# A change to a kernel

A Trainium2 kernel in raw Bass. Each change is traced through the code before it is run; then its result is given, and at the end why.

## The inputs

From the reference program:

~~~python
D_MODEL = 1024
BATCH = 1
SEQ = 128
DEPTH = 2
DEC_BATCH = 1
DEC_SEQ = 512
PAST_LEN = 128
GRID_W = 64
ROPE_THETA = 10000.0
Q_BLOCK = 128
EPS = 1e-6
HEAD_DIM = 64
CHUNK = 128
A_GROUPS = 8
A_GROUP_DIM = 64
A_WIDTH = A_GROUPS * A_GROUP_DIM
B_HEADS = 8
B_KV_HEADS = 2
B_GROUP = B_HEADS // B_KV_HEADS
B_WIDTH = B_HEADS * HEAD_DIM
EV_IN = 2 * A_WIDTH + B_WIDTH + 2 * B_KV_HEADS * HEAD_DIM
EV_SPLITS = (A_WIDTH, 2 * A_WIDTH, 2 * A_WIDTH + B_WIDTH, 2 * A_WIDTH + B_WIDTH + B_KV_HEADS * HEAD_DIM)
EV_OUT = A_WIDTH + B_WIDTH
C_HEADS = 8
C_NOPE = 64
C_ROPE = 32
C_V = 64
C_Q_LORA = 256
C_KV_LORA = 128
C_WIDTH = C_HEADS * C_V
D_WIDTH = 512
D_CONV = 3
OD_IN = C_Q_LORA + C_KV_LORA + C_ROPE + 3 * D_WIDTH
OD_SPLITS = (C_Q_LORA, C_Q_LORA + C_KV_LORA, C_Q_LORA + C_KV_LORA + C_ROPE,
             C_Q_LORA + C_KV_LORA + C_ROPE + D_WIDTH, C_Q_LORA + C_KV_LORA + C_ROPE + 2 * D_WIDTH)
OD_OUT = C_WIDTH + D_WIDTH
N_EXPERTS = 16
EXPERT_FF = 512
~~~

The reference program's inputs, by name, type and shape:

~~~text
x_prompt: float32 [1, 128, 1024]
x_sample: float32 [1, 512, 1024]
c: float32 [1, 1024]
cache_attn_k: float32 [1, 1, 2, 128, 64]
cache_attn_v: float32 [1, 1, 2, 128, 64]
cache_mla_ckv: float32 [1, 1, 128, 128]
cache_mla_krope: float32 [1, 1, 128, 32]
c_ctx: float32 [1024]
w_mod: float32 [2, 1024, 6144]
b_mod: float32 [2, 6144]
norm1: float32 [2, 1024]
norm2: float32 [2, 1024]
ev_w_in: float32 [1, 1024, 1792]
ev_q_norm: float32 [1, 64]
ev_k_norm: float32 [1, 64]
ev_w_s: float32 [1, 8, 128, 128]
ev_b_s: float32 [1, 8, 128]
ev_w_out: float32 [1, 1024, 1024]
od_w_in: float32 [1, 1024, 1952]
od_q_a_norm: float32 [1, 256]
od_kv_a_norm: float32 [1, 128]
od_w_uq: float32 [1, 256, 768]
od_w_ukv: float32 [1, 128, 1024]
od_conv_w: float32 [1, 3, 512]
od_w_out: float32 [1, 1024, 1024]
moe_router: float32 [2, 1024, 16]
moe_w_gate: float32 [2, 16, 1024, 512]
moe_w_up: float32 [2, 16, 1024, 512]
moe_w_down: float32 [2, 16, 512, 1024]
final_norm: float32 [1024]
~~~

## The kernel

This version passes the check below. Parts that the changes do not touch are left out, as marked.

~~~python
from contextlib import ExitStack
import numpy as np
import concourse.bass as bass
from concourse import mybir
F32 = mybir.dt.float32
F32R = mybir.dt.float32r
U32 = mybir.dt.uint32
ALU = mybir.AluOpType
ACT = mybir.ActivationFunctionType
AX = mybir.AxisListType
P = 128
D = 1024
KD = D // P
NL, NC = 512, 128
T = NL + NC
HT = T // 2
NT = T // P
LAYERS = 2
# ... lines 19 to 23 left out
QL, KVL, ROPE, NOPE = 256, 128, 32, 64
QKC = NOPE + ROPE
KEYS = P + T
E = 16
CAP_L, CAP_C = 2 * NL // E, 2 * NC // E
CAP = CAP_L + CAP_C
# ... lines 30 to 32 left out
MODC = 512
MODS = 6 * D // MODC
# ... lines 35 to 53 left out
    return STEPS[i] is None or STEPS[i][1] == NL // P - 1
def context_place(j):
# ... lines 56 to 64 stand in the diff
    def __init__(self):
        self.full, self.freed, self.reader, self.banks, self.order = {}, {}, {}, {}, []
        self.count = {"act": 0, "dve": 0}
        self.ring = 0
    def add(self, name, banks, reader, in_order=True):
        assert name not in self.full, name
        self.order.append(name)
        self.full[name] = len(self.order)
        self.reader[name], self.banks[name] = reader, banks
        if in_order:
            self.frees(name)
    def frees(self, name):
        self.count[self.reader[name]] += 1
        self.freed[name] = self.count[self.reader[name]]
    def one(self, name, reader, banks=1):
        b = self.ring % 8
        if banks == 2:
            b = (b + b % 2) % 8
        self.add(name, list(range(b, b + banks)), reader)
        self.ring = b + banks
# ... lines 85 to 93 left out
def plan_psum():
    p = PsumPlan()
    one = p.one
    def mod(at):
        chunks = MOD_AT[at]
        for n, c in enumerate(chunks):
            one(("mod rows", c), "act")
            if n:
                one(("mod turned", c - 1), "dve")
        if chunks:
            one(("mod turned", chunks[-1]), "dve")
# ... lines 105 to 117 left out
    for L in range(LAYERS):
# ... lines 119 to 168 left out
        for n in range(len(STEPS) + LAG[L] + 1):
# ... lines 170 to 175 left out
            if 0 <= n - LAG[L] < len(STEPS):
                for b in range(len(turned_banks(n - LAG[L]))):
                    p.add((L, "T", n - LAG[L], b), [4 + b], "act")
            i = n - LAG[L] - 1
            if i >= 0 and last_of_round(i):
# ... lines 181 to 201 stand in the diff
        one((L, "moe", "ctx0"), "dve"), one((L, "moe", "ctx1"), "dve")
        for k in range(KD):
            one((L, "moe", k), "dve")
    return p
def plan_weights(a):
# ... lines 207 to 213 left out
    def rows(w):
        return w.rearrange("(k p) n -> p k n", p=P)
    after = {"va": lambda m: ("va", m, 2), "kv": lambda m: "v", "ckv": lambda m: "kr", "cq": lambda m: ("cq", 1)}
    def mod(at):
        for c in MOD_AT[at]:
            L, j = divmod(c, MODS)
            for half in range(2):
                piece(("mod", c, half), rows(a["w_mod"][L])[:, 4 * half:4 * half + 4, MODC * j:MODC * (j + 1)], False,
                      ("mod_used", c + 1) if half == 0 else ("mod rows", c))
    mod("start")
    for L in range(LAYERS):
# ... lines 225 to 227 left out
        for kind, at in IN[L]:
            m = seen[kind] = seen.get(kind, -1) + 1
            width = KVL + ROPE if kind == "ckv" else 256
            used = after[kind](m) if kind in after else (kind, 2 * m + 1)
            piece((kind, m), rows(a["ev_w_in" if L == 0 else "od_w_in"][0])[:, :, at:at + width], True, used)
        def out(m):
            piece((L, "out", m), rows(a["ev_w_out" if L == 0 else "od_w_out"][0])[:, :, 256 * m:256 * m + 256], True, (L, "out", 2 * m + 1))
        if L == 0:
            out(0), out(1), mod("qk"), mod("first scores"), out(2), out(3)
        else:
            out(0), out(1), mod("cq")
# ... lines 239 to 245 stand in the diff
    return stream, {x["key"]: x for x in stream}, {x["q"]: x for x in stream if x["split"]}
PIECES = {"g0": -2, "g1": -1, "u0": 0, "u1": 1, "d0": 8, "d1": 9}
def lin(e, mul, add):
    if isinstance(e, int):
        return mul * e + add
# ... lines 251 to 254 left out
def first(e):
    return e if isinstance(e, int) else e[1]
def piece_number(e, what, add=0):
# ... lines 258 to 262 left out
def trunk(nc, a, out):
    plan = plan_psum()
    stream, piece, split_piece = plan_weights(a)
    with ExitStack() as ctx:
        def sb(name, n, dt=F32, rows=P):
            return ctx.enter_context(nc.sbuf_tensor(name, [rows, n], dt))
        def sem(name):
            return ctx.enter_context(nc.semaphore(name))
        xT_ = sb("xT", KD * T)
# ... lines 272 to 277 left out
        cs = sb("cs", 2 * NL)
# ... lines 279 to 282 left out
        mod_ = sb("mod", LAYERS * 48 * 2)
# ... lines 284 to 291 left out
        gate_dram = nc.dram_tensor("gate_dram", (KD, 2, P), F32).ap()
# ... lines 293 to 297 left out
        ident, ones_d, blk64 = cst[:, C_ID:C_ID + P], cst[:, C_ONED:C_ONED + P], cst[:, C_BLK:C_BLK + P]
# ... lines 299 to 304 left out
        mod = mod_[:, :].rearrange("p (l j k g) -> p l j k g", l=LAYERS, j=6, k=KD)
        mod_blocks = mod_[:, :].rearrange("p (c g) -> p c g", g=2)
        def mod_blocks_of(L, j):
            at = 2 * KD * (6 * L + j)
            return mod_[:, at:at + 2 * KD]
# ... lines 310 to 335 left out
        cq = v3(arena, 7040, 2, T)
# ... lines 337 to 349 left out
        soft = {0: arena[:, 13440:13504], 1: arena[:, 11776:11840]}
# ... lines 351 to 358 left out
        aff, aff_e = v3(arena, 8224, NT, E), v3(arena, 8304, NT, E)
# ... lines 360 to 364 left out
        gates = arena[0:CAP, 7408:7408 + E]
        slots = arena[0:CAP, 7424:7424 + E].bitcast(U32)
        x_hi, x_lo = v3(h_hi_, 0, KD, CAP), v3(h_lo_, 0, KD, CAP)
        t_hi, t_lo = v3(h_hi_, 640, KF, CAP), v3(h_lo_, 640, KF, CAP)
        xtok = v3(arena, 7552, NT, D)
# ... lines 370 to 376 stand in the diff
        psum_full = sem("psum_full")
        freed = {"act": sem("freed_act"), "dve": sem("freed_dve")}
        stage_in = [sem(f"stage_in{s}") for s in range(SLOTS)]
        hi_ready, lo_ready, mod_used, moe_used = (sem(n) for n in ("hi_ready", "lo_ready", "mod_used", "moe_used"))
        silu_ready, silu_exp = sem("silu_ready"), sem("silu_exp")
        pick_ready, cs_in, attn_w_in, cache_v_in, ukv_in = (sem(n) for n in ("pick_ready", "cs_in", "attn_w_in", "cache_v_in", "ukv_in"))
        router_hi, router_lo = sem("router_hi_ready"), sem("router_lo_ready")
        log_done, root_done = sem("log_done"), sem("root_done")
        sq_ready, sq_used, sq_added, h_scaled, h_summed, h_hi_ready, h_lo_ready = (
            sem(n) for n in ("sq_ready", "sq_used", "sq_added", "h_scaled", "h_summed", "h_hi_ready", "h_lo_ready"))
        proj_norm, head_root_ready = sem("proj_norm"), sem("head_root_ready")
        roped = sem("roped")
        k_swapped, perm_ready = sem("k_swapped"), sem("perm_ready")
        cat_hi, cat_lo = sem("cat_hi"), sem("cat_lo")
        o_hi = sem("o_hi")
        new_out = sem("new_out")
# ... lines 393 to 399 stand in the diff
        x_added, x_squared, mean_ready, y_done, y_out = (sem(n) for n in ("x_added", "x_squared", "mean_ready", "y_done", "y_out"))
        gathered = [sem(f"gathered{s}") for s in range(AHEAD)]
        rows_full, rows_hi, rows_lo, silu_done, hid_ready, hidT_full, hidT_hi, hidT_lo, y_ready = (
            sem(n) for n in ("rows_full", "rows_hi", "rows_lo", "silu_done", "hid_ready", "hidT_full", "hidT_hi", "hidT_lo", "y_ready"))
        hid_step = sem("hid_step")
        scattered, acc_in = sem("scattered"), sem("acc_in")
        dve_step = sem("dve_step")
        def filled(eng, name):
            eng.wait_ge(psum_full, plan.full[name])
        def emptied(eng, name):
            eng.wait_ge(freed[plan.reader[name]], plan.freed[name])
        def bank(name, i=0):
            return psum[:, plan.banks[name][i], :]
        def pair(name, rows=P, n=T):
# ... lines 414 to 418 left out
        def halves(name, rows=P):
# ... lines 420 to 459 left out
        def _(sp):
# ... lines 461 to 513 left out
            sp.wait_ge(scattered, 16 * E * LAYERS)
            for t in range(NT):
                sp.dma_start(acc_out[t], acc_dram[LAYERS - 1][P * t:P * t + P, :]).then_inc(acc_out_in[t], 16)
# ... lines 517 to 520 left out
            sp.wait_ge(y_out, 16 * NT)
        @block.gpsimd
        def _(pool):
            def add_squares(L, which):
                for k in range(1, KD - 1):
                    pool.wait_ge(sq_ready, SQUARES[L, which] + k + 1)
                    if k >= 2:
                        pool.wait_ge(sq_added, (KD - 2) * (2 * L + which) + k - 1)
                    nc.gpsimd.tensor_tensor(rstd, rstd, sq[k % 2], ALU.add).then_inc(sq_added, 1)
# ... lines 530 to 542 left out
            pool.dma_start(cs[:, :], a["rope_even"]).then_inc(cs_in, 16)
            pool.dma_start(vtok_e[:, 0, :].rearrange("p (g d) -> p g d", g=KV),
                           a["cache_attn_v"][0, 0].rearrange("g s d -> s g d")).then_inc(cache_v_in, 16)
            def clear(L):
                pool.dma_start(acc_dram[L].rearrange("(p t) (b n) -> p (t b) n", p=P, b=2),
                               zeros.rearrange("p (o n) -> p o n", o=1).to_broadcast([P, 2 * NT, D // 2])).then_inc(zero_out, 16)
            for L in range(LAYERS):
                if L == 0:
# ... lines 551 to 554 left out
                    pool.dma_start(out["new_v"][0, 0].rearrange("g s d -> s g d"),
                                   vtok_e[:, 5, :].rearrange("p (g d) -> p g d", g=KV)).then_inc(new_out, 16)
                    emptied(pool, "new k")
                    pool.dma_start(out["new_k"][0, 0].rearrange("g s d -> s g d"),
                                   small[:, P:2 * P].rearrange("p (g d) -> p g d", g=KV)).then_inc(new_out, 16)
# ... lines 560 to 563 left out
                else:
                    add_squares(1, 0)
                    emptied(pool, (0, "moe", KD - 1))
                    for r in range(4):
                        pool.dma_start(cs[32 * r:32 * r + 32, :], a["rope_odd"]).then_inc(cs_in, 16)
                    pool.wait_ge(new_out, 32)
# ... lines 570 to 583 left out
                    pool.dma_start(w_uk.rearrange("p (h c) -> p h c", h=HEADS), ukv[:, :, 0:NOPE]).then_inc(ukv_in, 16)
                    pool.dma_start(w_uv.rearrange("p (h c) -> p h c", h=HEADS), ukv[:, :, NOPE:NOPE + HD]).then_inc(ukv_in, 16)
# ... lines 586 to 601 stand in the diff
                    pool.wait_ge(h_out[s], 16 * (L + 1))
                def gather(e):
# ... lines 604 to 607 left out
                def scatter(e):
                    pool.wait_ge(y_ready, E * L + e + 1)
                    if e == 0 and L == LAYERS - 1:
                        pool.wait_ge(x_stored, 16 * NT)
                    if e + L:
                        pool.wait_ge(scattered, 16 * (E * L + e))
                    pool.indirect_dma_start(acc_dram[L], bass.IndirectOffsetOnAxis(slots[:, e:e + 1], 0), ysb[e % 2], None,
# ... lines 615 to 620 stand in the diff
                    scatter(e)
                pool.wait_ge(scattered, 16 * E * (L + 1))
                if L < LAYERS - 1:
                    pool.dma_start(xtok, acc_dram[L].rearrange("(t p) d -> p t d", p=P)).then_inc(acc_in, 16)
            pool.wait_ge(new_out, 16 * 4)
        @block.tensor
        def _(pe):
            squared, added = [0], [0]
            def begin(name):
                for other in plan.before(name):
                    emptied(pe, other)
# ... lines 632 to 674 left out
            def modulation(at):
                chunks = MOD_AT[at]
                for n, c in enumerate(chunks):
                    mod_rows(c)
                    if n:
                        turn_mod(c - 1)
                if chunks:
                    turn_mod(chunks[-1])
            def mod_rows(c):
                begin(("mod rows", c))
                for half in range(2):
                    pc = piece[("mod", c, half)]
                    w = slot(pc).rearrange("p (k n) -> p k n", k=4)
                    pe.wait_ge(stage_in[pc["p"] % SLOTS], arrived(pc["p"]))
                    for k in range(4):
                        ins = mm(bank(("mod rows", c))[32 * k:32 * k + 32, :], sP[:, 4 * half + k, :], w[:, k, :], half == 0, half == 1)
                    ins.then_inc(psum_full if half else mod_used, 1)
            def turn_mod(c):
                emptied(pe, ("mod rows", c))
                begin(("mod turned", c))
                for b in range(MODC // P):
                    ins = pe.transpose(bank(("mod turned", c))[:, P * b:P * b + P], mrow[:, P * b:P * b + P], ident)
                ins.then_inc(psum_full, 1)
# ... lines 698 to 742 left out
            pe.transpose(bank("cols")[:, 0:R_END], small[0:R_END, 0:P], ident[0:R_END, 0:R_END]).then_inc(psum_full, 1)
# ... lines 744 to 754 left out
            for L in range(LAYERS):
# ... lines 756 to 839 left out
                else:
# ... lines 841 to 887 left out
                    pe.transpose(bank("new ckv")[:, 0:P], ckv[:, P + NL:KEYS], ident).then_inc(psum_full, 1)
                    begin("new kr")
                    pe.transpose(bank("new kr")[:, 0:ROPE], kr[0:ROPE, P + NL:KEYS], ident[0:ROPE, 0:ROPE]).then_inc(psum_full, 1)
# ... lines 891 to 899 left out
                def scores(i):
# ... lines 901 to 958 left out
                for n in range(len(STEPS) + LAG[L] + 1):
                    if n < len(STEPS):
                        if L == 1 and n == 1:
                            pe.wait_ge(roped, 8)
# ... lines 963 to 969 left out
                    if L == 1 and n == LAG[L] + 1:
                        emptied(pe, ("vp", NT))
                    if n - LAG[L] - 1 >= 0:
                        values(n - LAG[L] - 1)
                pe.wait_ge(cat_lo, L + 1)
# ... lines 975 to 984 stand in the diff
                for k in range(KD):
                    h_tile(h0 + KD + k + 1)
                    c = slice(E * (KD * L + k), E * (KD * L + k) + E)
                    for half in range(2):
# ... lines 989 to 994 stand in the diff
                begin(name)
# ... lines 996 to 1002 stand in the diff
                    ins = pe.transpose(bank((L, "aff"))[0:E, P * t:P * t + P], aff[:, t, :], ident)
# ... lines 1004 to 1037 stand in the diff
                def turn_rows(e):
                    s = e % AHEAD
# ... lines 1040 to 1057 left out
                def gate(e):
# ... lines 1059 to 1105 left out
        def _(act):
            squares_used, logs = [0], [0]
            def freeing(ins):
                ins.then_inc(freed["act"], 1)
            def evacuate(name, dst, src, **kw):
                filled(act, name)
                freeing(nc.scalar.activation(dst, src, ACT.Copy, **kw))
            def split(key):
# ... lines 1114 to 1117 left out
                if key == ("ckv", 0):
                    (hi, src), (hi4, src4) = spread_key(w_hi, pc)
                    nc.scalar.activation(hi, src, ACT.Copy)
                    nc.scalar.activation(hi4, src4, ACT.Copy).then_inc(hi_ready, 1)
                    return
                nc.scalar.activation(split_slot(w_hi, pc["q"], pc["n"]), slot(pc), ACT.Copy).then_inc(hi_ready, 1)
            def squares_for_pool(L, which, before):
                for k in range(KD):
                    if k == 0 and before is not None:
                        filled(act, before)
                    if k >= 3:
                        act.wait_ge(sq_added, (KD - 2) * (2 * L + which) + k - 2)
                    emptied(act, x_last(L, which, k))
                    nc.scalar.activation(rstd if k == 0 else sq[k % 2], xT[:, k, :], ACT.Square).then_inc(sq_ready, 1)
            def root_of(L, which):
                emptied(act, (L, "norm", which))
                nc.scalar.activation(rstd, var, ACT.Ln).then_inc(log_done, 1)
                logs[0] += 1
                act.wait_ge(log_done, logs[0])
                nc.scalar.activation(rstd, rstd, ACT.Exp, scale=-0.5).then_inc(root_done, 1)
            def shifted(L, which):
                if which == 0:
                    for k in range(KD):
                        act.wait_ge(h_scaled, KD * 2 * L + k + 1)
                        for g, grp in enumerate(GROUPS):
                            ins = nc.scalar.activation(h_hi[:, k, grp], hf[k % 2][:, grp], ACT.Identity,
                                                       bias=mod[:, L, 0, k, g:g + 1])
                        ins.then_inc(h_hi_ready, 1)
                    return
                for k in range(KD + 1):
                    if k < KD:
# ... lines 1149 to 1151 left out
                        for g, grp in enumerate(GROUPS):
                            ins = nc.scalar.activation(h_sum[k][:, grp], hf[k % 2][:, grp], ACT.Identity,
                                                       bias=mod[:, L, 3, k, g:g + 1])
                        ins.then_inc(h_summed, 1)
# ... lines 1156 to 1163 stand in the diff
                        filled(act, ("mod turned", c - 1))
                    evacuate(("mod rows", c), mrow[:, :], bank(("mod rows", c)))
# ... lines 1166 to 1191 left out
            for L in range(LAYERS):
# ... lines 1193 to 1202 left out
                if L == 0:
                    act.wait_ge(router_in, 32)
                    nc.scalar.activation(rt_hi[:, :], arena[:, 12672:12928], ACT.Copy).then_inc(router_hi, 1)
# ... lines 1206 to 1241 left out
                    nc.scalar.activation(h_hi_[:, 0:4 * T], gated[:, :, :].rearrange("p m n -> p (m n)"), ACT.Copy).then_inc(cat_hi, 1)
                    act.wait_ge(roped, 1)
                    emptied(act, "cache k")
                    nc.scalar.activation(kX[64:128, :], kT[0:64, :], ACT.Copy).then_inc(k_swapped, 1)
                    nc.scalar.activation(kX[0:64, :], kT[64:128, :], ACT.Copy).then_inc(k_swapped, 1)
                    modulation("qk")
                else:
# ... lines 1249 to 1254 left out
                    nc.scalar.activation(sq[0], cq[:, 0, :], ACT.Square).then_inc(sq_ready, 1)
                    nc.scalar.activation(sq[1], cq[:, 1, :], ACT.Square).then_inc(sq_ready, 1)
# ... lines 1257 to 1265 left out
                    for name, squared, root in (("cq norm", sq[1], rstd), ("ckv norm", sq[0], rstd_kv)):
                        emptied(act, name)
                        nc.scalar.activation(root, squared, ACT.Ln).then_inc(log_done, 1)
                        logs[0] += 1
                    for n, root in enumerate((rstd, rstd_kv)):
                        act.wait_ge(log_done, logs[0] - 1 + n)
                        nc.scalar.activation(root, root, ACT.Exp, scale=-0.5).then_inc(root_done, 1)
# ... lines 1273 to 1281 left out
                    nc.scalar.activation(h_hi_[:, 4 * T:8 * T], yT[:, :, :].rearrange("p m n -> p (m n)"), ACT.Copy).then_inc(cat_hi, 1)
# ... lines 1283 to 1299 left out
                def exponent(i):
# ... lines 1301 to 1304 left out
                    for a in range(2):
                        act.wait_ge(s_max, 2 * (len(STEPS) * L + i) + a + 1)
                        src = pair_at((L, "S", i), 2 * a)
                        if STEPS[i] is None:
                            for j in range(PAIRS):
                                n = PAIRS * a + j
                                at = 512 * (j // 2) + P * (j % 2)
                                ins = nc.scalar.activation(p[:, P * n:P * n + P], src[:, at:at + P], ACT.Exp,
                                                           bias=soft[L][:, 24 + n:25 + n], accum_out=soft[L][:, 32 + n:33 + n])
                        else:
                            ins = nc.scalar.activation(p[:, LKEYS * a:LKEYS * a + LKEYS], src[:, 0:LKEYS], ACT.Exp,
                                                       bias=largest(i, a), accum_out=total(i, a))
                    freeing(ins)
                def turned(i):
# ... lines 1319 to 1322 left out
                def head_out(i):
# ... lines 1324 to 1332 left out
                    nc.scalar.activation(dst, src, ACT.Copy).then_inc(o_hi, 1)
                for n in range(len(STEPS) + LAG[L] + 2):
# ... lines 1335 to 1338 left out
                    if L == 0 and n < len(MOD_AT["first scores"]):
                        modulation("first scores", slice(n, n + 1))
                    if 0 <= n - LAG[L] < len(STEPS):
                        turned(n - LAG[L])
                    if n == (7, 4)[L]:
# ... lines 1344 to 1361 stand in the diff
                    evacuate((L, "h", t), htok[t % 4].rearrange("t (k q) -> t k q", k=KD),
                             pair((L, "h", t), n=D).rearrange("t (q k) -> t k q", k=KD))
# ... lines 1364 to 1377 stand in the diff
                    m, m0 = piece_number(e, what), piece_number(first(e), what)
                    p0, q0 = moe_p[L] + m0, moe_q[L] + m0
                    act.wait_ge(stage_in[p0 % SLOTS], arrived(p0))
# ... lines 1381 to 1400 stand in the diff
                        .then_inc(rows_hi, 1)
                def hidden_split(e):
                    act.wait_ge(hidT_full, lin(e, 1, n0 + 1))
                    nc.scalar.activation(t_hi.rearrange("p f n -> p (f n)"), psum[:, 2, 0:KF * CAP], ACT.Copy).then_inc(hidT_hi, 1)
                def gate_silu(e):
                    act.wait_ge(moe_used, piece_number(e, "u1", 6 * n0 + 1))
                    nc.scalar.activation(sig, psum[0:CAP, 4 + first(e) % 2, :], ACT.Silu).then_inc(silu_done, 1)
# ... lines 1408 to 1459 left out
        def _(dve):
            step_count, roots = [0], [0]
            def then(ins):
                step_count[0] += 1
                ins.then_inc(dve_step, 1)
                dve.wait_ge(dve_step, step_count[0])
            def freeing(ins):
                ins.then_inc(freed["dve"], 1)
# ... lines 1468 to 1477 left out
                rest(split_slot(w_lo, pc["q"], pc["n"]), slot(pc), split_slot(w_hi, pc["q"], pc["n"])).then_inc(lo_ready, 1)
            def newton(x, root):
# ... lines 1480 to 1494 stand in the diff
                                                             rstd[:, grp], ALU.mult, ALU.mult)
                    ins.then_inc(h_scaled, 1)
                if which == 0:
                    for k in range(KD + 1):
                        if k < KD:
                            scaled(k)
                        if k >= 1:
                            j = k - 1
                            dve.wait_ge(h_hi_ready, KD * 2 * L + j + 1)
                            for g, grp in enumerate(GROUPS):
                                ins = nc.vector.scalar_tensor_tensor(h_lo[:, j, grp], hf[j % 2][:, grp], mod[:, L, 0, j, g:g + 1],
                                                                     h_hi[:, j, grp].bitcast(F32), ALU.add, ALU.subtract)
                            ins.then_inc(h_lo_ready, 1)
# ... lines 1508 to 1515 stand in the diff
                            dve.wait_ge(h_summed, KD * L + k - 1)
                        scaled(k)
# ... lines 1518 to 1525 stand in the diff
                    filled(dve, name)
                    for m in range(4):
# ... lines 1528 to 1536 left out
            def turned_mod(c):
                nb = MODC // P
                name = ("mod turned", c)
                filled(dve, name)
                new = mod_blocks[:, nb * c:nb * c + nb, :]
                groups = bank(name).rearrange("p (b k r) -> p b r k", b=nb, k=4)[:, :, 0:2, :]
# ... lines 1543 to 1549 stand in the diff
                    for g in range(2):
                        ins = nc.vector.scalar_tensor_tensor(amul[:, L, which, :, g], mod[:, L, 1 + 3 * which, :, g], 1.0,
                                                             cols[:, r + KD * L:r + KD * L + KD], ALU.add, ALU.mult)
                    then(ins)
            def modulation(at, part=slice(None)):
                for c in MOD_AT[at][part]:
                    turned_mod(c)
# ... lines 1557 to 1580 left out
            for L in range(LAYERS):
# ... lines 1582 to 1587 left out
                if L == 0:
# ... lines 1589 to 1600 left out
                    def gate(m):
# ... lines 1602 to 1612 left out
                    nc.vector.scalar_tensor_tensor(head_root, head_var, 1.5, head_root, ALU.add, ALU.mult).then_inc(head_root_ready, 1)
# ... lines 1614 to 1624 left out
                    for n, m in enumerate(QK_ORDER):
                        filled(dve, ("qk rot", m))
                        if n > 0:
                            dve.wait_ge(roped, n)
# ... lines 1629 to 1631 left out
                        nc.vector.tensor_tensor(x, x, tmp[0], ALU.add).then_inc(roped, 1)
# ... lines 1633 to 1635 left out
                else:
# ... lines 1637 to 1659 left out
                    def rotate(name, x):
# ... lines 1661 to 1663 left out
                        nc.vector.tensor_tensor(x, x, tmp[1], ALU.add).then_inc(roped, 1)
# ... lines 1665 to 1695 left out
                    for r in range(2):
                        dve.wait_ge(roped, 6 + r)
# ... lines 1698 to 1769 left out
                norm(L, 1)
                name = (L, "logits turned")
                filled(dve, name)
# ... lines 1773 to 1785 stand in the diff
                    c8 = slice(8 * r, 8 * r + 8)
                    then(nc.vector.max(vals[rows, c8], from_))
                    then(nc.vector.max_index(idx[rows, c8], vals[rows, c8], from_))
                    if r < CAP_L // 8 - 1:
                        then(nc.vector.match_replace(from_, vals[rows, c8], from_, -1.0))
                    if r == CAP_C // 8 - 1:
                        ctx_idx = idxf[CTX_ROW:RANKED, 0:CAP_C]
# ... lines 1793 to 1798 stand in the diff
                    m0 = piece_number(first(e), what)
                    dve.wait_ge(hi_ready, piece_number(e, what, moe_q[L] + 1))
                    s = PIECE * ((moe_p[L] + m0) % SLOTS)
                    rest(split_slot(w_lo, moe_q[L] + m0), stage[:, s:s + PIECE], split_slot(w_hi, moe_q[L] + m0)).then_inc(lo_ready, 1)
# ... lines 1803 to 1806 left out
                def hidden_split(e):
                    dve.wait_ge(hidT_hi, lin(e, 1, n0 + 1))
                    rest(t_lo.rearrange("p f n -> p (f n)"), psum[:, 2, 0:KF * CAP], t_hi.rearrange("p f n -> p (f n)")).then_inc(hidT_lo, 1)
                def hidden(e):
                    dve.wait_ge(silu_done, lin(e, 1, n0 + 1))
                    nc.vector.tensor_tensor(hid, psum[0:CAP, 3, :], sig, ALU.mult).then_inc(hid_ready, 1)
                def rows_out(e):
# ... lines 1814 to 1816 left out
                    if e == 0:
                        dve.wait_ge(gate_rows_in, 32)
                    if e >= 2:
                        dve.wait_ge(scattered, 16 * (n0 + e - 1))
                    nc.vector.scalar_tensor_tensor(ysb[e % 2].rearrange("p (b n) -> p b n", b=2), psum[0:CAP, 6:8, :], gates[:, e:e + 1],
                                                   gate_rows.rearrange("p (b n) -> p b n", b=2), ALU.mult, ALU.mult).then_inc(y_ready, 1)
                def step(e, more=True):
# ... lines 1824 to 1829 left out
                    expert_split(e, "d1")
                    if more:
                        rows_split(plus(e, 2))
                        expert_split(plus(e, 2), "g0")
# ... lines 1834 to 1842 stand in the diff
                rows_split(1)
                hidden(0)
# ... lines 1845 to 1858 left out
            for t in range(NT):
                mean, root = squares_out[:, t:t + 1], root_out[:, t:t + 1]
                dve.wait_ge(x_squared, t + 1)
                nc.vector.tensor_scalar(mean, mean, 1.0 / D, EPS, ALU.mult, ALU.add).then_inc(mean_ready, 1)
# ... lines 1863 to 1865 left out
                nc.vector.scalar_tensor_tensor(x_out[t], acc_out[t], root, gain_rows, ALU.mult, ALU.mult).then_inc(y_done, 1)
# ... lines 1867 to 1906 left out
~~~

## The check

Each version is built for the chip and then run in the instruction-level simulator with its race detector on. The run must end, and the outputs must be finite and agree with the reference within bounds. A version can fail by a data race, a semaphore race, a deadlock, NaN or inf, wrong values, a read of memory that it has not written, or a refusal by the build. The simulator fills memory that was never written with NaN and refuses most reads of bytes that still belong to an earlier tile.

## Change 1, to the kernel above

~~~diff
--- before.py
+++ after.py
@@ -56,9 +56,9 @@
     return 2 * (j % 2) + j // 2
 def turned_banks(i):
     return (512, 512) if STEPS[i] is None else (512, 512, 256)
-MOD_AT = {"start": [0, 1, 2, 3], "qk": [4, 5], "first scores": [6, 7], (0, "out"): [8, 9], (0, "norm"): [], (0, "apply"): [10, 11], (0, "soft"): [],
-          (0, "top"): [12, 13, 14], "acc": [15, 16], "next norm": [17], "cq": [18, 19], (1, "out"): [20, 21], (1, "norm"): [],
-          (1, "apply"): [22, 23], (1, "soft"): [], (1, "top"): []}
+MOD_AT = {"start": [0, 1, 2, 3], "qk": [4, 5], "first scores": [6, 7], (0, "sum"): [8], (0, "root"): [9, 10],
+          (0, "rank"): [11], (0, "top"): [12], "acc": [13, 14, 15, 16], "next norm": [17], "cq": [18, 19], (1, "sum"): [20],
+          (1, "root"): [21, 22], (1, "rank"): [23], (1, "top"): []}
 IN = {0: [("va", 512), ("va", 768), ("q", 1024), ("q", 1280), ("kv", 1536), ("u", 0), ("u", 256)],
       1: [("cq", 0), ("ckv", 256), ("gc", 928), ("gc", 1184), ("hv", 1440), ("hv", 1696), ("gb", 416), ("gb", 672)]}
 class PsumPlan:
@@ -181,21 +181,38 @@
                 p.add((L, "O", round_of(i)), [7], "dve")
         for m in range(KD):
             p.add((L, "out", m), [2 * (m % 3), 2 * (m % 3) + 1], "dve")
+        (summed,), (rooted, later) = MOD_AT[(L, "sum")], MOD_AT[(L, "root")]
+        ranked, last = MOD_AT[(L, "rank")], MOD_AT[(L, "top")]
+        p.add(("mod rows", summed), [4], "act")
         p.add((L, "norm", 1), [6, 7], "dve")
+        p.add(("mod turned", summed), [5], "dve")
+        p.add(("mod rows", rooted), [0], "act"), p.add(("mod turned", rooted), [1], "dve")
+        p.add(("mod rows", later), [2], "act")
+        p.add(("mod turned", later), [3], "dve", in_order=False)
+        p.add((L, "logits"), [4, 5], "act")
+        p.add((L, "logits turned"), [6], "dve")
+        p.frees(("mod turned", later))
+        p.add((L, "aff"), [4], "act"), p.add((L, "aff ctx"), [5], "act")
+        for c in ranked:
+            p.add(("mod rows", c), [6], "act")
+        for t in range(NT):
+            p.add((L, "h", t), [2 * (t % 3), 2 * (t % 3) + 1], "act")
+        for c in ranked:
+            p.add(("mod turned", c), [6], "dve", in_order=False)
+        if L == LAYERS - 1:
+            for t in range(NT):
+                p.add(("x out", t), [2 * ((t + 2) % 3), 2 * ((t + 2) % 3) + 1], "act")
+        p.add((L, "gates ctx"), [7], "act")
+        for c in last:
+            p.add(("mod rows", c), [4], "act")
+        p.add((L, "gates"), [5 if L == 0 else 2], "dve")
+        for c in last:
+            p.add(("mod turned", c), [7], "dve", in_order=False)
+        for c in ranked + last:
+            p.frees(("mod turned", c))
+        if L == LAYERS - 1:
+            p.add("gate rows", [7], "act")
         p.ring = 0
-        mod((L, "out")), mod((L, "norm")), mod((L, "apply"))
-        one((L, "logits"), "act", 2)
-        one((L, "logits turned"), "dve")
-        mod((L, "soft"))
-        one((L, "aff"), "act"), one((L, "aff ctx"), "act")
-        for t in range(NT):
-            one((L, "h", t), "act", 2)
-        if L == LAYERS - 1:
-            one("gate rows", "act")
-            for t in range(NT):
-                one(("x out", t), "act", 2)
-        mod((L, "top"))
-        one((L, "gates ctx"), "act"), one((L, "gates"), "act")
         if L == LAYERS - 1:
             continue
         mod("acc")
@@ -239,7 +256,7 @@
             for n in range(2):
                 stream.append(dict(key=(L, "lent", n), split=False, used=(L, "O", PAIRS), p=len(stream), q=None, src=None))
             out(2), out(3)
-        mod((L, "out")), mod((L, "norm")), mod((L, "apply")), mod((L, "soft")), mod((L, "top"))
+        mod((L, "sum")), mod((L, "root")), mod((L, "rank")), mod((L, "top"))
         for m in range(6 * E):
             q = sum(x["split"] for x in stream)
             stream.append(dict(key=(L, "moe", m), split=True, used=("moe_used", 6 * E * L + m + 1), p=len(stream), q=q, n=PIECE))
@@ -370,7 +387,7 @@
         x_out = [arena[:, at:at + D] for at in (6144, 9248, 10272, 11296, 12320)]
         acc_out = [arena[:, at:at + D] for at in (0, 2048, 3072, 4096, 5120)]
         squares_out, root_out = rowmax, rowsum
-        gate_rows, gain_rows = xT_[0:CAP, 0:D], xT_[:, D:2 * D]
+        gate_rows, gain_rows = xT_[0:CAP, 0:D], cs[:, :]
         gate_turned = small[0:2 * KD, 0:P]
         consts_in, rows_in, x_in, router_in, sel_in, zeroed, zero_out = (
             sem(n) for n in ("consts_in", "rows_in", "x_in", "router_in", "sel_in", "zeroed", "zero_out"))
@@ -393,7 +410,7 @@
         s_max, s_norm = sem("s_max"), sem("s_norm")
         aff_exp, aff_done, topk_done = (sem(n) for n in ("aff_exp", "aff_done", "topk_done"))
         h_out = [sem(f"h_out{s}") for s in range(4)]
-        ranked_ctx = sem("ranked_ctx")
+        ranked_ctx, modulated = sem("ranked_ctx"), sem("modulated")
         gate_turned_out, gate_rows_in, gain_rows_in, x_stored = (
             sem(n) for n in ("gate_turned_out", "gate_rows_in", "gain_rows_in", "x_stored"))
         acc_out_in = [sem(f"acc_out_in{t}") for t in range(NT)]
@@ -586,16 +603,11 @@
                     emptied(pool, "new kr")
                     pool.dma_start(out["new_ckv"][0, 0], small[:, 160:160 + KVL]).then_inc(new_out, 16)
                     pool.dma_start(out["new_kr"][0, 0], small[:, 288:288 + ROPE]).then_inc(new_out, 16)
-                add_squares(L, 1)
-                if L == LAYERS - 1:
-                    emptied(pool, ("x out", NT - 1))
+                    pool.wait_ge(roped, 8)
                     pool.dma_start(gain_rows.rearrange("q (k p) -> q k p", k=KD),
                                    a["final_norm"].rearrange("(o k p) -> o k p", o=1, p=P).to_broadcast([P, KD, P])).then_inc(gain_rows_in, 16)
-                    pool.wait_ge(gate_turned_out, 16)
-                    for rows, g in ((slice(0, CAP_L), 0), (slice(CAP_L, CAP), 1)):
-                        pool.dma_start(gate_rows[rows, :].rearrange("q (k p) -> q k p", k=KD),
-                                       gate_dram[:, g, :].rearrange("(o k) p -> o k p", o=1).to_broadcast([rows.stop - rows.start, KD, P]))\
-                            .then_inc(gate_rows_in, 16)
+                add_squares(L, 1)
+                emptied(pool, (L, "gates ctx"))
                 emptied(pool, (L, "gates"))
                 pool.wait_ge(h_out[0], 16 * 2 * (L + 1))
                 for s in (1, 2, 3):
@@ -615,6 +627,13 @@
                                             compute_op=ALU.add).then_inc(scattered, 16)
                 for e in range(AHEAD):
                     gather(e)
+                if L == LAYERS - 1:
+                    emptied(pool, ("x out", NT - 1))
+                    pool.wait_ge(gate_turned_out, 16)
+                    for rows, g in ((slice(0, CAP_L), 0), (slice(CAP_L, CAP), 1)):
+                        pool.dma_start(gate_rows[rows, :].rearrange("q (k p) -> q k p", k=KD),
+                                       gate_dram[:, g, :].rearrange("(o k) p -> o k p", o=1).to_broadcast([rows.stop - rows.start, KD, P]))\
+                            .then_inc(gate_rows_in, 16)
                 for e in range(E):
                     if e + AHEAD < E:
                         gather(e + AHEAD)
@@ -975,10 +994,14 @@
                 mixed = tuple(range(KD)) if L == 0 else (4, 5, 6, 7, 0, 1, 2, 3)
                 for m in range(KD):
                     project((L, "out", m // 2), [(L, "out", m)], at=(P * (m % 2),), tiles=mixed, halfway=(L, "O", PAIRS))
+                (summed,), (rooted, later) = MOD_AT[(L, "sum")], MOD_AT[(L, "root")]
+                ranked, last = MOD_AT[(L, "rank")], MOD_AT[(L, "top")]
+                mod_rows(summed)
                 norm_sum_of_two((L, "norm", 1))
-                modulation((L, "out"))
-                modulation((L, "norm"))
-                modulation((L, "apply"))
+                turn_mod(summed)
+                mod_rows(rooted)
+                turn_mod(rooted)
+                mod_rows(later)
                 name = (L, "logits")
                 begin(name)
                 pe.wait_ge(router_lo, 1)
@@ -989,6 +1012,8 @@
                         tk = slice(HT * half, HT * half + HT)
                         ins = passes(bank(name, half)[0:E, 0:HT], (rt_hi[:, c], rt_lo[:, c]), (h_hi[:, k, tk], h_lo[:, k, tk]),
                                      k == 0, k == KD - 1)
+                    if k == 4:
+                        turn_mod(later)
                 ins.then_inc(psum_full, 1)
                 emptied(pe, name)
                 name = (L, "logits turned")
@@ -996,7 +1021,6 @@
                 for t in range(NT):
                     ins = pe.transpose(bank(name)[:, E * t:E * t + E], lgT[:, P * t:P * t + P], ident[0:E, 0:E])
                 ins.then_inc(psum_full, 1)
-                modulation((L, "soft"))
                 pe.wait_ge(aff_done, L + 1)
                 begin((L, "aff"))
                 for t in range(4):
@@ -1004,34 +1028,41 @@
                 ins.then_inc(psum_full, 1)
                 begin((L, "aff ctx"))
                 mm(bank((L, "aff ctx"))[CTX_ROW:RANKED, 0:P], aff[:, 4, :], ident, True, True).then_inc(psum_full, 1)
+                for c in ranked:
+                    mod_rows(c)
                 for t in range(NT):
                     begin((L, "h", t))
                     for k in range(KD):
                         ins = pe.transpose(pair((L, "h", t), n=D)[:, P * k:P * k + P], h_sum[k][:, P * t:P * t + P], ident)
                     ins.then_inc(psum_full, 1)
+                for c in ranked:
+                    turn_mod(c)
                 if L == LAYERS - 1:
-                    emptied(pe, ("mod turned", LAYERS * MODS - 1))
-                    begin("gate rows")
-                    pe.transpose(bank("gate rows")[0:2 * KD, 0:P], mod_blocks_of(L, 5), ident).then_inc(psum_full, 1)
                     for t in range(NT):
                         begin(("x out", t))
                         for k in range(KD):
                             ins = pe.transpose(pair(("x out", t), n=D)[:, P * k:P * k + P], xT[:, k, P * t:P * t + P], ident)
                         ins.then_inc(psum_full, 1)
-                modulation((L, "top"))
                 pe.wait_ge(ranked_ctx, L + 1)
                 begin((L, "gates ctx"))
                 both = ident[CTX_ROW:RANKED, CTX_ROW:RANKED]
                 mm(bank((L, "gates ctx"))[CAP_L:CAP, 0:E], vals[CTX_ROW:RANKED, 0:CAP_C], both, True, True)
                 mm(bank((L, "gates ctx"))[CAP_L:CAP, E:2 * E], idxf[CTX_ROW:RANKED, 0:CAP_C], both, True, True).then_inc(psum_full, 1)
+                for c in last:
+                    mod_rows(c)
                 pe.wait_ge(topk_done, L + 1)
                 begin((L, "gates"))
                 pe.transpose(bank((L, "gates"))[0:CAP_L, 0:E], vals[0:E, :], ident[0:E, 0:E])
                 pe.transpose(bank((L, "gates"))[0:CAP_L, E:2 * E], idxf[0:E, :], ident[0:E, 0:E]).then_inc(psum_full, 1)
-                if MOD_AT[(L, "top")]:
-                    emptied(pe, ("mod turned", MOD_AT[(L, "top")][-1]))
+                for c in last:
+                    turn_mod(c)
+                    emptied(pe, ("mod turned", c))
                 if L == LAYERS - 1:
-                    emptied(pe, ("x out", NT - 1))
+                    pe.wait_ge(modulated, 1)
+                    begin("gate rows")
+                    pe.transpose(bank("gate rows")[0:2 * KD, 0:P], mod_blocks_of(L, 5), ident).then_inc(psum_full, 1)
+                if L == LAYERS - 1:
+                    emptied(pe, "gate rows")
                 emptied(pe, (L, "gates"))
                 emptied(pe, (L, "h", NT - 1))
                 n0 = E * L
@@ -1156,8 +1187,8 @@
                     if k >= 1:
                         act.wait_ge(h_summed, KD * L + k)
                         nc.scalar.activation(h_hi[:, k - 1, :], h_sum[k - 1], ACT.Copy).then_inc(h_hi_ready, 1)
-                    if k in (3, 6):
-                        modulation((L, "apply"), slice(0, 1) if k == 3 else slice(1, 2))
+                    if k == 3:
+                        modulation((L, "root"), slice(1, 2))
             def modulation(at, part=slice(None)):
                 for c in MOD_AT[at][part]:
                     if c > 0:
@@ -1344,18 +1375,18 @@
                         split((L, "out", 2))
                 split((L, "out", 3))
                 squares_for_pool(L, 1, (L, "T", len(STEPS) - 1, 2))
+                modulation((L, "sum"))
                 root_of(L, 1)
-                modulation((L, "out"))
-                modulation((L, "norm"))
+                modulation((L, "root"), slice(0, 1))
                 shifted(L, 1)
                 evacuate((L, "logits"), two(lgT), halves((L, "logits"), E))
                 emptied(act, (L, "logits turned"))
                 nc.scalar.activation(aff_e[:, :, :].rearrange("p t e -> p (t e)"), aff[:, :, :].rearrange("p t e -> p (t e)"),
                                      ACT.Exp).then_inc(aff_exp, 1)
                 act.preload_act_table_set("silu_and_others")
-                modulation((L, "soft"))
                 evacuate((L, "aff"), work, bank((L, "aff"))[0:E, :])
                 evacuate((L, "aff ctx"), work_ctx[:, 0:NC], bank((L, "aff ctx"))[CTX_ROW:RANKED, 0:NC])
+                modulation((L, "rank"))
                 for t in range(NT):
                     if t == 4:
                         act.wait_ge(h_out[0], 16 * (2 * L + 1))
@@ -1364,14 +1395,16 @@
                     emptied(act, (L, "h", t))
                     act.dma_start(h_dram[L][P * t:P * t + P, :], htok[t % 4]).then_inc(h_out[t % 4], 16)
                 if L == LAYERS - 1:
-                    act.wait_ge(new_out, 16 * 4)
-                    evacuate("gate rows", gate_turned, bank("gate rows")[0:2 * KD, 0:P])
-                    emptied(act, "gate rows")
-                    act.dma_start(gate_dram.rearrange("k g p -> (k g) p"), gate_turned).then_inc(gate_turned_out, 16)
                     for t in range(NT):
                         evacuate(("x out", t), x_out[t], pair(("x out", t), n=D))
                         emptied(act, ("x out", t))
                         act.dma_start(acc_dram[L][P * t:P * t + P, :], x_out[t]).then_inc(x_stored, 16)
+                if L == 0:
+                    act.wait_ge(new_out, 32)
+                filled(act, (L, "gates ctx"))
+                src = bank((L, "gates ctx"))[CAP_L:CAP, :]
+                nc.scalar.activation(gates[CAP_L:CAP, :], src[:, 0:E], ACT.Copy)
+                freeing(nc.scalar.activation(slots[CAP_L:CAP, :], src[:, E:2 * E], ACT.Copy))
                 modulation((L, "top"))
                 n0 = E * L
                 def expert_split(e, what):
@@ -1381,20 +1414,13 @@
                     used(act, split_piece[q0 - SPLITS])
                     nc.scalar.activation(split_slot(w_hi, q0), stage[:, PIECE * (p0 % SLOTS):PIECE * (p0 % SLOTS) + PIECE], ACT.Copy)\
                         .then_inc(hi_ready, 1)
-                for what in ("g0", "g1", "u0")[:2 + L]:
+                for what in ("g0", "g1", "u0"):
                     expert_split(0, what)
-                if L == 0:
-                    act.wait_ge(new_out, 32)
-                filled(act, (L, "gates ctx"))
-                src = bank((L, "gates ctx"))[CAP_L:CAP, :]
-                nc.scalar.activation(gates[CAP_L:CAP, :], src[:, 0:E], ACT.Copy)
-                freeing(nc.scalar.activation(slots[CAP_L:CAP, :], src[:, E:2 * E], ACT.Copy))
-                filled(act, (L, "gates"))
-                src = bank((L, "gates"))[0:CAP_L, :]
-                nc.scalar.activation(gates[0:CAP_L, :], src[:, 0:E], ACT.Copy)
-                freeing(nc.scalar.activation(slots[0:CAP_L, :], src[:, E:2 * E], ACT.Copy))
-                if L == 0:
-                    expert_split(0, "u0")
+                if L == LAYERS - 1:
+                    act.wait_ge(new_out, 16 * 4)
+                    evacuate("gate rows", gate_turned, bank("gate rows")[0:2 * KD, 0:P])
+                    emptied(act, "gate rows")
+                    act.dma_start(gate_dram.rearrange("k g p -> (k g) p"), gate_turned).then_inc(gate_turned_out, 16)
                 def rows_split(e):
                     act.wait_ge(rows_full, lin(e, 1, n0 + 1))
                     nc.scalar.activation(x_hi.rearrange("p (b k) n -> p b (k n)", b=2), psum[:, 0:2, 0:4 * CAP], ACT.Copy)\
@@ -1480,15 +1506,19 @@
                 then(nc.vector.tensor_tensor(x, x, root, ALU.mult))
                 then(nc.vector.scalar_tensor_tensor(x, x, -0.5, root, ALU.mult, ALU.mult))
                 then(nc.vector.scalar_tensor_tensor(root, x, 1.5, root, ALU.add, ALU.mult))
-            def root_of(name, width=D):
+            def root_of(name, width=D, meanwhile=()):
                 filled(dve, name)
                 freeing(nc.vector.tensor_scalar(var, pair(name), D / width, EPS, ALU.mult, ALU.add))
+                for c in meanwhile:
+                    turned_mod(c)
                 roots[0] += 1
                 dve.wait_ge(root_done, roots[0])
                 newton(var, rstd)
             def norm(L, which):
                 if (L, which) != (0, 0):
-                    root_of((L, "norm", which))
+                    root_of((L, "norm", which), meanwhile=MOD_AT[(L, "sum")] if which == 1 else ())
+                if which == 1:
+                    modulation((L, "root"), slice(0, 1))
                 def scaled(k):
                     for g, grp in enumerate(GROUPS):
                         ins = nc.vector.scalar_tensor_tensor(hf[k % 2][:, grp], xT[:, k, grp], amul[:, L, which, k, g:g + 1],
@@ -1508,8 +1538,6 @@
                             if j < KD - 1:
                                 dve.wait_ge(h_lo_ready, KD * 2 * L + j + 1)
                     return
-                modulation((L, "out"))
-                modulation((L, "norm"))
                 for k in range(KD + 2):
                     if k < KD:
                         if k >= 2:
@@ -1518,8 +1546,6 @@
                     if k >= 2:
                         dve.wait_ge(h_hi_ready, KD * (2 * L + 1) + k - 1)
                         rest(h_lo[:, k - 2, :], h_sum[k - 2], h_hi[:, k - 2, :]).then_inc(h_lo_ready, 1)
-                    if k in (4, 7):
-                        modulation((L, "apply"), slice(0, 1) if k == 4 else slice(1, 2))
             def add_to_x(L, names, j):
                 for b in range(2):
                     name = (*names, f"ctx{b}")
@@ -1543,7 +1569,11 @@
                 freeing(nc.vector.tensor_reduce(new, groups, AX.X, ALU.add))
                 emptied(dve, name)
                 bias = bcol[:, nb * c:nb * c + nb].rearrange("p (b o) -> p b o", o=1).to_broadcast([P, nb, 2])
-                then(nc.vector.tensor_tensor(new, new, bias, ALU.add))
+                ins = nc.vector.tensor_tensor(new, new, bias, ALU.add)
+                if c == LAYERS * MODS - 1:
+                    ins.then_inc(modulated, 1)
+                else:
+                    then(ins)
                 L, j = divmod(c, MODS)
                 if j in (3, 9):
                     which, r = (0, R_N1) if j == 3 else (1, R_N2)
@@ -1773,13 +1803,13 @@
                 lg = bank(name)[:, 0:NT * E].rearrange("p (t e) -> p t e", t=NT)
                 then(nc.vector.tensor_reduce(rowmax, lg, AX.X, ALU.max))
                 freeing(nc.vector.tensor_tensor(aff[:, :, :], lg, rowmax.rearrange("p (t o) -> p t o", o=1).to_broadcast([P, NT, E]), ALU.subtract))
-                modulation((L, "soft"))
                 then(nc.vector.memset(work_ctx[:, NC:NL], -1.0))
                 dve.wait_ge(aff_exp, L + 1)
                 then(nc.vector.tensor_reduce(rowsum, aff_e[:, :, :], AX.X, ALU.add))
                 then(nc.vector.reciprocal(rowsum, rowsum))
                 nc.vector.tensor_tensor(aff[:, :, :], aff_e[:, :, :], rowsum.rearrange("p (t o) -> p t o", o=1).to_broadcast([P, NT, E]), ALU.mult)\
                     .then_inc(aff_done, 1)
+                modulation((L, "root"), slice(1, 2))
                 emptied(dve, (L, "aff ctx"))
                 for r in range(CAP_L // 8):
                     rows, from_ = (slice(0, RANKED), work_both) if r < CAP_C // 8 else (slice(0, E), work)
@@ -1793,6 +1823,13 @@
                         then(nc.vector.tensor_copy(ctx_idx, idx[CTX_ROW:RANKED, 0:CAP_C]))
                         nc.vector.tensor_scalar(ctx_idx, ctx_idx, float(NL), None, ALU.add).then_inc(ranked_ctx, 1)
                 nc.vector.tensor_copy(idxf[0:E, :], idx[0:E, :]).then_inc(topk_done, 1)
+                filled(dve, (L, "gates"))
+                if L == 0:
+                    dve.wait_ge(new_out, 32)
+                src = bank((L, "gates"))[0:CAP_L, :]
+                nc.vector.tensor_copy(gates[0:CAP_L, :], src[:, 0:E])
+                freeing(nc.vector.tensor_copy(slots[0:CAP_L, :], src[:, E:2 * E]))
+                modulation((L, "rank"))
                 modulation((L, "top"))
                 n0 = E * L
                 def expert_split(e, what):
@@ -1834,9 +1871,10 @@
                     hidden(plus(e, 1))
                     if more:
                         expert_split(plus(e, 2), "g1")
-                for what in ("g0", "g1", "u0"):
-                    expert_split(0, what)
+                expert_split(0, "g0")
+                expert_split(0, "g1")
                 rows_split(0)
+                expert_split(0, "u0")
                 expert_split(0, "u1")
                 expert_split(1, "g0")
                 expert_split(1, "g1")
~~~

### Trace

1. The hunks in order.
 - `MOD_AT`: keys become sum, root, rank and top; layer 0 top goes from three chunks to one; "acc" goes from [15, 16] to [13, 14, 15, 16].
 - `plan_psum`: hand-placed banks from `mod rows` to `gate rows`, with `p.ring = 0` now after them.
 - Weight stream: new key order.
 - `gain_rows` moves to `cs`; new semaphore `modulated`.
 - Pool: gain load after `roped` 8; a wait on both gates names; the gate-row loads follow the first gathers.
 - PE: new order of modulation, h, x out, gates and gate rows.
 - ACT: the same reorder; it keeps only `gates ctx`.
 - DVE: `meanwhile`, root slices, `gates` evacuation, `rank`, and u0 after `rows_split(0)`.

2. Do the fill counts match PE order? The plan adds rows 8, norm, turned 8, rows 9, turned 9, rows 10, turned 10, logits, logits turned, aff, aff ctx, rows 11, h 0 to 4, turned 11, gates ctx, rows 12, gates, turned 12. PE issues the same order; `turn_mod(later)` fires at k == 4, inside logits but before its increment. Layer 1 adds x out after turned 23, and gate rows last. PE agrees.

3. Do the freed counts match? DVE frees norm, turned 8, turned 9, logits turned, turned 10, gates, turned 11, turned 12. The plan delays `frees` for turned 10, 11 and 12 to exactly those places. ACT frees rows 8, 9, 10, logits, aff, aff ctx, rows 11, h, x out, gates ctx, rows 12, gate rows. Both match, so no wait is off by one.

4. Can `turn_mod(later)` deadlock inside logits? PE at k = 4 has waited for tile 4. ACT evacuates rows 10 in its k == 3 trip, and tile 4's high part is made in its k = 5 trip. ACT first waits for turned 9, which PE issued before logits. No cycle.

5. Are modulation values ready? The second norm's scale needs blocks j = 4, from chunks 8 and 9. DVE runs 8 in `meanwhile` and 9 before `scaled`; j == 9 builds `amul`. Chunks 20 and 21 do the same in layer 1. The shift needs chunks 6 and 7, done earlier. Layer 1's first norm needs 12 to 15, all in top and acc.

6. Does `modulated` cover the gate transpose? MODS = 12, so `LAYERS * MODS - 1` is 23, in layer 1's rank. `mod_blocks_of(1, 5)` starts at 16 * 11 = 176 and covers chunks 22 and 23. Chunk 22 ends with `then`; chunk 23 increments `modulated`, and PE waits for 1. Chunk 23 has j = 11, so no later step in `turned_mod` reads it.

7. The DVE gates copy reads PSUM and writes SBUF, legal for VectorE. It writes partitions 0 to 63, ACT 64 to 79. Pool waits for both names before gathering. Both engines wait `new_out` 32 in layer 0.

8. Is `cs` free for the gain rows? It holds 2 * 512 = 1024 columns, equal to D. Four query tiles and one key tile give `roped` 5 in layer 0; two query tiles and the rope key bring it to 8. The wait on 8 follows the last rotation. The products feeding each sum are in lines left out, but the sum consumes them.

9. Expert start. In layer 1 PE waits for gate rows emptied, which ACT does after g0, g1 and u0. Those need staging, and DVE's splits of g0 and g1 do not depend on gate rows. DVE then runs `rows_split(0)` before u0; ACT's u0 does not need DVE's u0. The printed lines show no cycle. Pool's gate-row loads come before scatter 0 and wait only on ACT and PE work already reachable.

10. The banks of "acc". `one` takes `ring % 8`, and `p.ring = 0` stands just before it in layer 0. Four chunks run as rows 13: 0; rows 14: 1; turned 13: 2; rows 15: 3; turned 14: 4; rows 16: 5; turned 15: 6; turned 16: 7. Before the change, the ring from 0 at the start of the tail ran on through gates at 7, so acc took rows 15: 0, rows 16: 1, turned 15: 2, turned 16: 3.

11. Who else holds banks 6 and 7? `rows_out` reads `psum[0:CAP, 6:8, :]` and increments `y_ready`. These expert outputs are raw banks, not names in the plan. For turned 15 on bank 6 the last planned holder is turned 11, freed before the experts; for bank 7 it is turned 12. So `begin` has no planned name that waits for expert 15's output read.

12. Does another wait order them? Banks 0 to 5 are covered: PE cannot do expert 15's down product until row and hidden splits are consumed. For bank 6, `turn_mod(15)` waits for ACT's evacuation of rows 15; ACT waits for the filling of turned 14, PE's own work. The printed lines show no read of expert 15's output on that path. `rows_out(15)` even waits for scatter 13. The old acc used 0 to 3; the later moe names come after all scatters, hence after `y_ready`. PE's epilogue, lines 1059 to 1105, is left out; the printed lines show no closing wait.

13. The consequence follows the Trainium skill on PSUM: TensorE writing and ScalarE or VectorE reading one bank and quadrant together is a collision, and the hardware does not arbitrate. Quadrants 0 to 2 are shared, since CAP is 80 and the transpose writes all 128 partitions.

14. Weighing: counts, gates, gain rows and gate rows close. The one place left open is expert 15's output in banks 6 and 7 against turned 15 and turned 16 in layer 0. The forecast is a data race there, uncertain because PE's epilogue is not printed.

Verdict before the run: it fails with a data race (chance of passing: 46 in 100).

### Result

The version passed the check. It also gave the right result on a Trainium2 chip.

## Why change 1 passed

A near version failed with a data race:

~~~text
RaceCondition: Single-core race (core 0)
READ(mod) without proper synchronization with prior op WRITE(mod) which is DVE instruction #778, but this READ is only synchronized with DVE instructions through #777.
Prior Instruction I-12058 : DVE TensorTensor wait:S[freed_dve]>=114 out=[dt.float32@mod_set+184:[[192, 128], [1, 8]]] in=[dt.float32@mod_set+184:[[192, 128], [1, 8]], dt.float32@bcol_set+92:[[96, 128], [1, 4], [0, 2]]] op=AluOpType.add  update:S[dve_step]++1
[cut]
~~~

From that version to this one:

~~~diff
--- before.py
+++ after.py
@@ -411,5 +411,5 @@
         aff_exp, aff_done, topk_done = (sem(n) for n in ("aff_exp", "aff_done", "topk_done"))
         h_out = [sem(f"h_out{s}") for s in range(4)]
-        ranked_ctx = sem("ranked_ctx")
+        ranked_ctx, modulated = sem("ranked_ctx"), sem("modulated")
         gate_turned_out, gate_rows_in, gain_rows_in, x_stored = (
             sem(n) for n in ("gate_turned_out", "gate_rows_in", "gain_rows_in", "x_stored"))
@@ -1059,5 +1059,5 @@
                     emptied(pe, ("mod turned", c))
                 if L == LAYERS - 1:
-                    emptied(pe, ("mod turned", LAYERS * MODS - 1))
+                    pe.wait_ge(modulated, 1)
                     begin("gate rows")
                     pe.transpose(bank("gate rows")[0:2 * KD, 0:P], mod_blocks_of(L, 5), ident).then_inc(psum_full, 1)
@@ -1570,5 +1570,9 @@
                 emptied(dve, name)
                 bias = bcol[:, nb * c:nb * c + nb].rearrange("p (b o) -> p b o", o=1).to_broadcast([P, nb, 2])
-                then(nc.vector.tensor_tensor(new, new, bias, ALU.add))
+                ins = nc.vector.tensor_tensor(new, new, bias, ALU.add)
+                if c == LAYERS * MODS - 1:
+                    ins.then_inc(modulated, 1)
+                else:
+                    then(ins)
                 L, j = divmod(c, MODS)
                 if j in (3, 9):
~~~

The near version broke at the gate transpose. PE reads `mod_blocks_of(L, 5)`, columns 176 to 191 of `mod`. Chunk 23 writes columns 184 to 191 and is now the last modulation on DVE before that read. In `turned_mod` the bank is freed by the `tensor_reduce`, and the bias is added to `new` only after it. So `freed_dve` says the bank may be reused; it does not say the value is final. `pe.wait_ge(modulated, 1)` waits on the bias add itself. Chunk 22 ends in `then(ins)` earlier on DVE, so it is covered too.

The near version waited with `emptied(pe, ("mod turned", LAYERS * MODS - 1))`. Its message names I-12058, the `TensorTensor` add on `mod_set+184`, as DVE #778, with the read synchronized only through #777, likely the reduce. The add updated only `dve_step`, which PE does not wait for.

The kernel before change 1 had the same weak wait, but chunk 23 ran in the `apply` group. DVE passed its `then` before producing `aff_done`, and PE waited for `aff_done` before the gate transpose.

The rule comes from the message and the code: a reader must be ordered after the last write, not the one that frees the source bank.

The trace in hindsight. Steps 12 and 14 went wrong. The collision rule and the shared quadrants in step 13 are right, but its consequence holds only if the race of step 12 exists. Step 12 says "the printed lines show no closing wait" and step 14 turns that into a data race on banks 6 and 7. The ring count in step 10 is right, 6 for turned 15 and 7 for turned 16, but the count shows only that the banks moved. The printed lines show no unordered pair: where PE issues the "acc" work relative to its waits on expert 15 was never established. An absent line was taken as a missing wait, and the verdict should not have rested on it. The run reported no race there; which wait orders it is not pinned by the printed lines.

Step 6 reached the real risk and closed it correctly with `modulated`, including chunk 22 and j = 11. It did not say that `freed` counts the reduce, or that moving chunk 23 behind `aff_done` removed the old protection. That contrast marks `modulated` as the deliberate closing line.

To carry over. When a change moves a producer later, check that each consumer's wait covers the last write of the value, since a semaphore that frees the source PSUM bank may be incremented one instruction too early.
